# Same-engine ordering in the attention phase: the softmax factors on VectorE and the squared-row scratch on ScalarE

A Trainium2 kernel in raw Bass, reviewed for correctness before it was run.

## The reference

~~~python
import math
import jax, jax.numpy as jnp
from jax import lax
import numpy as np
D_MODEL = 1024
BATCH = 1
SEQ = 2048
DEPTH = 1
HEAD_DIM = 64
DIFF_V_DIM = 2 * HEAD_DIM
DIFF_HEADS = D_MODEL // (2 * DIFF_V_DIM)
SB_HEAD_DIM = HEAD_DIM
SB_HEADS = D_MODEL // (2 * SB_HEAD_DIM)
MIX_WIDTH = DIFF_HEADS * DIFF_V_DIM + SB_HEADS * SB_HEAD_DIM
DIFF_QK = DIFF_HEADS * 2 * HEAD_DIM
DIFF_V = DIFF_HEADS * DIFF_V_DIM
SB_QKV = SB_HEADS * SB_HEAD_DIM
IN_COLS = 2 * DIFF_QK + DIFF_V + 3 * SB_QKV
ROPE_DIM = HEAD_DIM // 4
ROPE_THETA = 500000.0
D_FF = ((8 * D_MODEL // 3 + 255) // 256) * 256
Q_BLOCK = 128
NORM_EPS = 1e-5
kernel_name = "hybrid_diffattn_stickbreaking_swiglu"
def rmsnorm(x, g, eps=NORM_EPS):
    xf = x.astype(jnp.float32)
    y = xf * lax.rsqrt(jnp.mean(xf * xf, axis=-1, keepdims=True) + eps)
    return (y * g.astype(jnp.float32)).astype(x.dtype)
def partial_rope(t, positions):
    half = ROPE_DIM // 2
    inv_freq = ROPE_THETA ** (-jnp.arange(half, dtype=jnp.float32) / half)
    ang = positions.astype(jnp.float32)[..., None] * inv_freq
    cos = jnp.cos(ang)[:, :, None, :]
    sin = jnp.sin(ang)[:, :, None, :]
    tf = t.astype(jnp.float32)
    x1, x2, rest = tf[..., :half], tf[..., half:ROPE_DIM], tf[..., ROPE_DIM:]
    return jnp.concatenate([x1 * cos - x2 * sin, x2 * cos + x1 * sin, rest], axis=-1)
def to_blocks(t):
    b, s = t.shape[:2]
    return t.reshape(b, s // Q_BLOCK, Q_BLOCK, *t.shape[2:]).swapaxes(0, 1)
def from_blocks(t):
    nb, b, qb = t.shape[:3]
    return t.swapaxes(0, 1).reshape(b, nb * qb, *t.shape[3:])
def differential_attention(q, k, v, lam):
    b, s = q.shape[:2]
    scale = HEAD_DIM ** -0.5
    key_idx = jnp.arange(s)
    def block(args):
        qb, i = args
        sc = jnp.einsum('bqhd,bkhd->bhqk', qb, k) * scale
        q_idx = i * Q_BLOCK + jnp.arange(Q_BLOCK)
        causal = key_idx[None, :] <= q_idx[:, None]
        sc = jnp.where(causal, sc, -jnp.inf)
        p = jax.nn.softmax(sc, axis=-1).reshape(b, DIFF_HEADS, 2, Q_BLOCK, s)
        a = p[:, :, 0] - lam * p[:, :, 1]
        return jnp.einsum('bhqk,bkhd->bqhd', a, v)
    out = lax.map(block, (to_blocks(q), jnp.arange(s // Q_BLOCK)))
    return from_blocks(out)
def stick_breaking_attention(q, k, v):
    b, s = q.shape[:2]
    scale = SB_HEAD_DIM ** -0.5
    key_idx = jnp.arange(s)
    def block(args):
        qb, i = args
        z = jnp.einsum('bqhd,bkhd->bhqk', qb, k) * scale
        q_idx = i * Q_BLOCK + jnp.arange(Q_BLOCK)
        strict = key_idx[None, :] < q_idx[:, None]
        log_beta = jax.nn.log_sigmoid(z)
        log_1mb = jnp.where(strict, jax.nn.log_sigmoid(-z), 0.0)
        later = lax.cumsum(log_1mb, axis=3, reverse=True) - log_1mb
        a = jnp.where(strict, jnp.exp(log_beta + later), 0.0)
        return jnp.einsum('bhqk,bkhd->bqhd', a, v)
    out = lax.map(block, (to_blocks(q), jnp.arange(s // Q_BLOCK)))
    return from_blocks(out)
def setup_inputs(seed: int = 0) -> dict:
    key = jax.random.key(seed)
    ks = jax.random.split(key, 18)
    f32 = jnp.float32
    def nrm(k, shape, scale):
        return jax.random.normal(k, shape, f32) * scale
    def gain(k, shape):
        return 1.0 + 0.02 * jax.random.normal(k, shape, f32)
    x = jax.random.normal(ks[0], (BATCH, SEQ, D_MODEL), f32)
    offset = jax.random.randint(ks[1], (BATCH, 1), 0, 1024, dtype=jnp.int32)
    positions = offset + jnp.arange(SEQ, dtype=jnp.int32)[None, :]
    return {
        "x": x,
        "positions": positions,
        "norm_attn_g": gain(ks[2], (DEPTH, D_MODEL)),
        "w_in": nrm(ks[3], (DEPTH, D_MODEL, IN_COLS), D_MODEL ** -0.5),
        "lambda_q1": nrm(ks[4], (DEPTH, HEAD_DIM), 0.1),
        "lambda_k1": nrm(ks[5], (DEPTH, HEAD_DIM), 0.1),
        "lambda_q2": nrm(ks[6], (DEPTH, HEAD_DIM), 0.1),
        "lambda_k2": nrm(ks[7], (DEPTH, HEAD_DIM), 0.1),
        "diff_subln_g": gain(ks[8], (DEPTH, DIFF_V_DIM)),
        "sb_norm_g": gain(ks[9], (DEPTH, SB_HEAD_DIM)),
        "w_out": nrm(ks[10], (DEPTH, MIX_WIDTH, D_MODEL), MIX_WIDTH ** -0.5),
        "norm_ffn_g": gain(ks[11], (DEPTH, D_MODEL)),
        "w_gate": nrm(ks[12], (DEPTH, D_MODEL, D_FF), D_MODEL ** -0.5),
        "w_up": nrm(ks[13], (DEPTH, D_MODEL, D_FF), D_MODEL ** -0.5),
        "w_down": nrm(ks[14], (DEPTH, D_FF, D_MODEL), D_FF ** -0.5),
        "final_norm_g": gain(ks[15], (D_MODEL,)),
    }
def reference(x, positions, norm_attn_g, w_in, lambda_q1, lambda_k1, lambda_q2, lambda_k2,
              diff_subln_g, sb_norm_g, w_out, norm_ffn_g, w_gate, w_up, w_down, final_norm_g):
    b, s, _ = x.shape
    f32 = jnp.float32
    for layer in range(DEPTH):
        lambda_init = 0.8 - 0.6 * math.exp(-0.3 * layer)
        h = rmsnorm(x, norm_attn_g[layer])
        proj = h @ w_in[layer]
        o1 = DIFF_QK
        o2 = o1 + DIFF_QK
        o3 = o2 + DIFF_V
        o4 = o3 + SB_QKV
        o5 = o4 + SB_QKV
        dq = proj[..., :o1].reshape(b, s, 2 * DIFF_HEADS, HEAD_DIM)
        dk = proj[..., o1:o2].reshape(b, s, 2 * DIFF_HEADS, HEAD_DIM)
        dv = proj[..., o2:o3].reshape(b, s, DIFF_HEADS, DIFF_V_DIM).astype(f32)
        dq = partial_rope(dq, positions)
        dk = partial_rope(dk, positions)
        lam = (jnp.exp(jnp.sum(lambda_q1[layer].astype(f32) * lambda_k1[layer].astype(f32)))
               - jnp.exp(jnp.sum(lambda_q2[layer].astype(f32) * lambda_k2[layer].astype(f32)))
               + lambda_init)
        d_out = differential_attention(dq, dk, dv, lam)
        d_out = rmsnorm(d_out, diff_subln_g[layer]) * (1.0 - lambda_init)
        d_out = d_out.reshape(b, s, DIFF_V).astype(x.dtype)
        sq = proj[..., o3:o4].reshape(b, s, SB_HEADS, SB_HEAD_DIM).astype(f32)
        sk = proj[..., o4:o5].reshape(b, s, SB_HEADS, SB_HEAD_DIM).astype(f32)
        sv = proj[..., o5:].reshape(b, s, SB_HEADS, SB_HEAD_DIM).astype(f32)
        s_out = stick_breaking_attention(sq, sk, sv)
        s_out = rmsnorm(s_out, sb_norm_g[layer]).reshape(b, s, SB_QKV).astype(x.dtype)
        mix = jnp.concatenate([d_out, s_out], axis=-1)
        x = x + mix @ w_out[layer]
        h2 = rmsnorm(x, norm_ffn_g[layer])
        x = x + (jax.nn.silu(h2 @ w_gate[layer]) * (h2 @ w_up[layer])) @ w_down[layer]
    return rmsnorm(x, final_norm_g)
_drawn_inputs = setup_inputs
def setup_inputs(seed=0):
    import zlib
    import numpy as np
    out = dict(_drawn_inputs(seed))
    spreads = {}
    factors = {'lambda_k1': 3.969,
     'lambda_q2': 4.241,
     'diff_subln_g': 5.965,
     'sb_norm_g': 4.571,
     'norm_ffn_g': 4.836,
     'final_norm_g': 2.862}
    for name, (base, spread) in spreads.items():
        noise = np.random.default_rng([zlib.crc32(name.encode()), seed]).standard_normal(out[name].shape)
        drawn = base * np.exp(spread * noise) if base else spread * noise
        out[name] = __import__('jax').numpy.asarray(drawn.astype(out[name].dtype))
    for name, factor in factors.items():
        out[name] = (out[name] * factor).astype(out[name].dtype)
    return out
~~~

## The kernel before

This version failed with a data race:

~~~text
RaceCondition: Single-core race (core 0)
WRITE(h_inverse) without proper synchronization with prior op READ(h_inverse) which is DVE instruction #386, but this WRITE is only synchronized with DVE instructions through #383.
Prior Instruction I-11883 : DVE TensorScalarPtr out=[dt.float32@h_more_set+5248:[[6144, 128], [1, 896]]] in=[dt.float32@h_more_set+1152:[[6144, 128], [1, 896]], dt.float32@h_inverse_set+2:[[4, 128], [1, 1]], dt.float32@h_more_set+3200:[[6144, 128], [1, 896]]] op0=AluOpType.mult reverse0=False op1=AluOpType.add reverse1=False apply_transpose=False is_tensor_scalar_addr=False is_scalar_tensor_tensor=True is_tensor_tensor_scan=False negate_second_output=False  update:S[h_d_combined]++1
Current Instruction I-11885 : DVE Reciprocal wait:S[h_d_exped]>=34 out=[dt.float32@h_inverse_set+2:[[4, 128], [1, 2]]] in=[dt.float32@h_both0_set+2:[[4, 128], [1, 2]]]  update:S[h_d_factored]++1
~~~

Parts that the change does not touch are left out, as marked.

~~~python
import math
from contextlib import ExitStack
import numpy as np
import concourse.bass as bass
from concourse import mybir
F32 = mybir.dt.float32
F32R = mybir.dt.float32r
BF16 = mybir.dt.bfloat16
I32 = mybir.dt.int32
ALU = mybir.AluOpType
ACT = mybir.ActivationFunctionType
AX = mybir.AxisListType
ds = bass.ds
P = 128
SEQ = 2048
D_MODEL = 1024
HEAD_DIM = 64
D_FF = 2816
EPS = 1e-5
KC = D_MODEL // P
TOK_TILES = SEQ // P
BLK = 512
BLOCKS = SEQ // BLK
TPB = BLK // P
GROUP = 512
HEADS = GROUP // HEAD_DIM
QK_TILES = GROUP // P
COL = {"dq": 0, "dk": 512, "dv": 1024, "sq": 1536, "sk": 2048, "sv": 2560}
SCALE = HEAD_DIM ** -0.5
LAMBDA_INIT = 0.8 - 0.6 * math.exp(-0.3 * 0)
MAGIC = 1.5 * 2 ** 23
# ... lines 32 to 35 left out
TWO_PI = two_pi_parts()
# ... lines 37 to 39 left out
def phase_norm(nc, x, g_row_dram, ident, hT_hi, hT_lo, w_first, w_first_dram, w_first_loaded):
    ctx = ExitStack()
    with ctx:
        sb = lambda n, s, d=F32: ctx.enter_context(nc.sbuf_tensor(n, s, d))
        sem = lambda n: ctx.enter_context(nc.semaphore(n))
        xt = sb("a_x", [P, TOK_TILES, D_MODEL])
        g_row = sb("a_g", [P, D_MODEL])
        junk = sb("a_junk", [P, D_MODEL])
        sumsq = sb("a_sumsq", [P, TOK_TILES])
        var = sb("a_var", [P, TOK_TILES])
        lnv = sb("a_lnv", [P, TOK_TILES])
        y0 = sb("a_y0", [P, TOK_TILES])
        nt = sb("a_newton", [P, TOK_TILES])
        rstd = sb("a_rstd", [P, TOK_TILES])
        bank = [ctx.enter_context(nc.psum_tensor(f"a_ps{i}", [P, 512], F32)) for i in range(8)]
        x_loaded = [sem(f"a_x_loaded{g}") for g in range(BLOCKS)]
        g_loaded = sem("a_g_loaded")
        squared, var_ready, ln_ready, y0_ready = sem("a_squared"), sem("a_var"), sem("a_ln"), sem("a_y0")
        dve_chain, scaled, turned = sem("a_dve"), sem("a_scaled"), sem("a_turned")
        hi_ready, lo_ready, act_chain = sem("a_hi"), sem("a_lo"), sem("a_act")
# ... lines 60 to 69 left out
        def _(act):
            def stats(g):
                act.wait_ge(x_loaded[g], 16)
                for t in range(g * TPB, (g + 1) * TPB):
                    if t:
                        act.wait_ge(squared, t)
                    act.activation(junk[:], xt[:, t, :], ACT.Square,
                                   accum_out=sumsq[:, t:t + 1]).then_inc(squared, 1)
                own = slice(g * TPB, (g + 1) * TPB)
                act.wait_ge(var_ready, g + 1)
# ... lines 80 to 93 left out
        def _(dve):
# ... lines 95 to 98 left out
            def scale_rows(g):
                own = slice(g * TPB, (g + 1) * TPB)
                dve.wait_ge(squared, (g + 1) * TPB)
                dve.tensor_scalar(var[:, own], sumsq[:, own], 1.0 / D_MODEL, EPS, ALU.mult, ALU.add)\
                   .then_inc(var_ready, 1)
                dve.wait_ge(y0_ready, g + 1)
# ... lines 105 to 124 left out
        def _(pe):
            for t in range(TOK_TILES):
                pe.wait_ge(scaled, t + 1)
                for half in range(2):
# ... lines 129 to 135 left out
QK_ORDER = ["sq", "sk", "dq", "dk"]
PAIRS = QK_TILES // 2
ALL_PAIRS = len(QK_ORDER) * PAIRS
def phase_qk(nc, w_qk, positions, invf_dram, perm_dram, hT_hi, hT_lo, qk_scratch, w_first, w_first_loaded,
             w_v, v_raw, v_loaded):
    ctx = ExitStack()
    with ctx:
        sb = lambda n, s, d=F32: ctx.enter_context(nc.sbuf_tensor(n, s, d))
        sem = lambda n: ctx.enter_context(nc.semaphore(n))
# ... lines 145 to 153 left out
        bank = [ctx.enter_context(nc.psum_tensor(f"b_ps{i}", [P, BLK], F32)) for i in range(BLOCKS)]
        rot_bank = [ctx.enter_context(nc.psum_tensor(f"b_rot{i}", [P, BLK], F32)) for i in range(2)]
# ... lines 156 to 319 left out
V_AHEAD = 3
V_SLOTS = V_AHEAD + 2
def phase_v(nc, w_v, v_raw, v_loaded, w_first, hT_hi, hT_lo, v_scratch):
    ctx = ExitStack()
    with ctx:
        sb = lambda n, s, d=F32: ctx.enter_context(nc.sbuf_tensor(n, s, d))
        sem = lambda n: ctx.enter_context(nc.semaphore(n))
# ... lines 327 to 330 left out
        bank = [ctx.enter_context(nc.psum_tensor(f"c_ps{i}", [P, GROUP], F32)) for i in range(4)]
# ... lines 332 to 337 left out
        def _(sp):
# ... lines 339 to 342 left out
            with sp.Fori(0, 2) as group:
                for t in range(TOK_TILES):
                    sp.wait_ge(copied, group * TOK_TILES + (t + 5))
                    sp.dma_start(v_scratch[ds(group, 1), t * P:(t + 1) * P, :].rearrange("o p n -> (o p) n"),
                                 v_out[:, t % 2, :]).then_inc(stored[t % 2], 16)
            for i in range(2):
                sp.wait_ge(stored[i], 16 + 16 * 2 * TOK_TILES // 2)
        @block.vector
        def _(dve):
# ... lines 352 to 356 left out
        def _(act):
# ... lines 358 to 363 left out
            with act.Fori(0, 2) as group:
                for t in range(TOK_TILES):
                    act.wait_ge(projected, group * TOK_TILES + (t + 1))
                    act.wait_ge(stored[t % 2], group * (16 * TOK_TILES // 2) + 16 * (t // 2 + 1))
                    act.activation(v_out[:, t % 2, :], bank[t % 4][:], ACT.Copy).then_inc(copied, 1)
        @block.tensor
        def _(pe):
            with pe.Fori(0, 2) as group:
                for t in range(TOK_TILES):
                    pe.wait_ge(copied, group * TOK_TILES + (t + 1))
                    for c in range(KC):
                        if t == 0:
                            pe.wait_ge(lo_split, group * KC + (c + 1))
                        for h, w in ((hT_hi, w_hi), (hT_lo, w_hi), (hT_hi, w_lo)):
                            mm = pe.matmul(bank[t % 4][:], h[:, c, t * P:(t + 1) * P],
                                           w[:, ds(group, 1), c, :].rearrange("p o n -> p (o n)"),
                                           start=(c == 0 and h is hT_hi and w is w_hi),
                                           stop=(c == KC - 1 and w is w_lo))
                    mm.then_inc(projected, 1)
CHUNK = 1024
CHUNK_TILES = CHUNK // P
PAIRS_OF_MAPS = 8
DIFF_PAIRS = 4
COLS = 2 * HEAD_DIM
HALF_SEQ = SEQ // 2
LAST_TILE = (TOK_TILES - 1) * P
ROUNDS = [(TOK_TILES - 1, None)] + [(TOK_TILES - 2 - t, t) for t in range(CHUNK_TILES - 1)] + [(CHUNK_TILES - 1, None)]
DIFF_BANKS = [[0, 13, 14, 15], [1, 2, 11, 12], [3, 4, 9, 10], [5, 6, 7, 8]]
STICK_BANKS = [[0, 1, 2, 11, 12, 13, 14, 15], [3, 4, 5, 6, 7, 8, 9, 10]]
def place_of(banks, tile):
    return next((b, tiles.index(tile)) for b, tiles in enumerate(banks) if tile in tiles)
def runs_of(tiles):
    cuts = [0] + [n for n in range(1, len(tiles)) if tiles[n] != tiles[n - 1] + 1] + [len(tiles)]
    return [(a, tiles[a], b - a) for a, b in zip(cuts, cuts[1:])]
def segments(big, small, c):
    if c == 0:
        return [dict(tile=big, key_tile=big + 1 - CHUNK_TILES, tiles=CHUNK_TILES, at=0, two=big >= CHUNK_TILES,
                     opens=True, closes=big < CHUNK_TILES)]
    rest = big + 1 - CHUNK_TILES
    found = [dict(tile=big, key_tile=0, tiles=rest, at=0, two=True, opens=False, closes=True)]
    if small is not None:
        found.append(dict(tile=small, key_tile=0, tiles=small + 1, at=rest, two=False, opens=True, closes=True))
    return found
def cols_of(seg):
    return slice(seg["at"] * P, (seg["at"] + seg["tiles"]) * P)
def score_matmuls(pe, z, q, k, m, segs, ident_bf, mask_bf):
    for bank in range(2):
        for seg in segs:
            a, b = max(seg["at"], 4 * bank), min(seg["at"] + seg["tiles"], 4 * bank + 4)
            if a >= b:
                continue
            first = seg["key_tile"] + a - seg["at"]
            out, keys = z[:, a * P:b * P], k[:, m, first * P:(first + b - a) * P]
            token = slice(seg["tile"] * P, (seg["tile"] + 1) * P)
            pe.matmul(out, q[:, m, 0, token], keys, start=True, stop=False)
            if first + b - a == seg["tile"] + 1:
                pe.matmul(z[:, (b - 1) * P:b * P], ident_bf[:], mask_bf[:], start=False, stop=False)
            mm = pe.matmul(out, q[:, m, 1, token], keys, start=False, stop=True)
    return mm
def phase_attention(nc, qk_scratch, v_scratch, lambdas_dram, g_diff_dram, g_stick_dram, ident, ident_bf, causal, strict,
                    mix_scratch, ffn_ahead, ffn_inputs):
    ctx = ExitStack()
    with ctx:
        sb = lambda n, s, d=F32: ctx.enter_context(nc.sbuf_tensor(n, s, d))
        sem = lambda n: ctx.enter_context(nc.semaphore(n))
        slot_base = nc.sbuf_base
        k_st, q_st, v_sb = [], [], []
        for s in range(2):
            k_st.append(sb(f"h_k{s}", [P, 2, SEQ], F32R))
            q_st.append(sb(f"h_q{s}", [P, 2, 2, SEQ], F32R))
            v_sb.append(sb(f"h_v{s}", [P, TOK_TILES, COLS]))
        F = ffn_ahead(slot_base)
        work = [sb(f"h_work{k}", [P, CHUNK]) for k in range(4)]
        more = sb("h_more", [P, 6 * CHUNK])
        attn_t = [sb(f"h_attn_t{u}", [P, CHUNK]) for u in range(2)]
        heads_out = [sb(f"h_out{s}", [P, TOK_TILES, COLS]) for s in range(2)]
        squares = sb("h_squares", [P, TOK_TILES, HEAD_DIM])
        junk = sb("h_junk", [P, COLS])
        g_diff, g_stick = sb("h_gdiff", [P, GROUP]), sb("h_gstick", [P, GROUP])
        zero = sb("h_zero", [P, 1])
        sumsq, var, rstd, exponent = (sb(f"h_{n}", [P, TOK_TILES]) for n in ("sumsq", "var", "rstd", "exponent"))
        s_sumsq, s_var, s_rstd = (sb(f"h_s{n}", [P, TOK_TILES]) for n in ("sumsq", "var", "rstd"))
        neg_max = [sb(f"h_negmax{r}", [P, 6]) for r in range(2)]
        row_sum = [sb(f"h_sum{r}", [P, 4]) for r in range(2)]
        both = [sb(f"h_both{r}", [P, 4]) for r in range(2)]
        neg_all, shift, weight = sb("h_negall", [P, 2]), sb("h_shift", [P, 4]), sb("h_weight", [P, 4])
        total, inverse, factor = (sb(f"h_{n}", [P, 4]) for n in ("total", "inverse", "factor"))
        neg_lam = sb("h_neglam", [P, 1])
        lambdas, lam_prod = sb("h_lambdas", [P, 4, HEAD_DIM]), sb("h_lamprod", [P, 2, HEAD_DIM])
        lam_dot, lam_exp = sb("h_lamdot", [P, 2]), sb("h_lamexp", [P, 2])
        probs = [[w[:] for w in work], [more[:, k * CHUNK:(k + 1) * CHUNK] for k in range(4)]]
        attn = [more[:, (4 + u) * CHUNK:(5 + u) * CHUNK] for u in range(2)]
        width = [SEQ + 1, HALF_SEQ - P + 1]
        stick = [[more[:, r * width[0]:(r + 1) * width[0]] for r in range(2)],
                 [more[:, 2 * width[0] + r * width[1]:2 * width[0] + (r + 1) * width[1]] for r in range(2)]]
        z = [ctx.enter_context(nc.psum_tensor(f"h_z{s}", [P, CHUNK], F32)) for s in range(2)]
        t_bank = ctx.enter_context(nc.psum_tensor("h_t", [P, CHUNK], F32))
        o_bank = [ctx.enter_context(nc.psum_tensor(f"h_o{s}", [P, GROUP], F32)) for s in range(2)]
        late_keys = [sem(f"h_late_keys{s}") for s in range(2)]
        early_keys = [sem(f"h_early_keys{s}") for s in range(2)]
        values = [sem(f"h_values{s}") for s in range(2)]
        queries = [sem(f"h_queries{s}") for s in range(2)]
        stored = [sem(f"h_stored{s}") for s in range(2)]
        names = ["scored", "maxed", "exped", "shifted", "weighed", "stats_chain", "factored", "scaled", "combined",
                 "transposed", "evacuated", "applied", "lambda_loaded", "lambda_ready", "lambda_chain", "g_loaded",
                 "squared", "pool_chain", "normed"]
        D = {n: sem(f"h_d_{n}") for n in names}
        names = ["scored", "gated", "scanned", "multiplied", "transposed", "evacuated", "applied", "ones_ready",
                 "var_ready", "powered", "norm_chain", "normed"]
        S = {n: sem(f"h_s_{n}") for n in names}
        o_copied = sem("h_o_copied")
        rounds, stats = [], [0, 0, 0]
        for p in range(DIFF_PAIRS):
            for r, (big, small) in enumerate(ROUNDS):
                two = big >= CHUNK_TILES
                rounds.append(dict(p=p, r=r, big=big, small=small, two=two, n=len(rounds), set=len(rounds) % 2,
                                   first_step=stats[0], first_unit=stats[1], twos=stats[2], steps=4 if two else 2,
                                   units=2 if two else 1))
                stats = [stats[0] + (4 if two else 2), stats[1] + (2 if two else 1), stats[2] + two]
        diff_steps, diff_units = stats[0], stats[1]
        units_through = lambda p: sum(R["units"] for R in rounds if R["p"] <= p)
        def step(R, k):
            m, c = divmod(k, 2) if R["two"] else (k, 0)
            return dict(m=m, c=c, g=R["first_step"] + k, z=k % 2, segs=segments(R["big"], R["small"], c))
        def unit(R, u):
            a = R["first_unit"] + u
            return dict(a=a, buf=a % 2, segs=segments(R["big"], R["small"], u), maps=(u, 2 + u) if R["two"] else (0, 1))
        def stat(seg, m, c):
            return 2 * m + c if seg["two"] else 4 + m
        sticks = []
        for p in range(DIFF_PAIRS, PAIRS_OF_MAPS):
            for m in range(2):
                head = 2 * (p - DIFF_PAIRS) + m
                for r, (big, small) in enumerate(ROUNDS):
                    for c in range(2 if big >= CHUNK_TILES else 1):
                        e = len(sticks)
                        sticks.append(dict(p=p, m=m, head=head, r=r, c=c, e=e, z=e % 2, slot=e % 4,
                                           row=(head * len(ROUNDS) + r) % 2, segs=segments(big, small, c),
                                           ends_head=r == len(ROUNDS) - 1,
                                           ends_bank={(4, 1): 0, (8, 0): 1}.get((r, c))))
        steps_through = lambda p: sum(1 for t in sticks if t["p"] <= p)
        head_end = lambda head: max(t["e"] for t in sticks if t["head"] == head)
# ... lines 506 to 520 left out
        def ends(p):
            return len(ROUNDS) * (p + 1) - 1
        def square_time(p, tile):
            return ends(p) + 3 + (tile if p == DIFF_PAIRS - 1 else tile // 2)
        def norm_time(p, quarter):
            return square_time(p, 4 * quarter + 3) + 1
        block = ctx.enter_context(nc.Block())
        @block.sync
        def _(sp):
            def load(p):
                s, rows = p % 2, (p % DIFF_PAIRS) * COLS
                q_row, k_row = (2 * GROUP + rows, 3 * GROUP + rows) if p < DIFF_PAIRS else (rows, GROUP + rows)
                def query(cols):
# ... lines 534 to 539 left out
                def keys(cols):
                    for part in range(2):
                        sp.dma_start(k_st[s][part * HEAD_DIM:(part + 1) * HEAD_DIM, :, cols].bitcast(F32),
                                     qk_scratch[part, k_row:k_row + COLS, cols].rearrange("(m r) t -> r m t", r=HEAD_DIM))\
                          .then_inc(late_keys[s] if cols.start else early_keys[s], 16)
                query(slice(LAST_TILE, SEQ))
                keys(slice(HALF_SEQ, SEQ))
                keys(slice(0, HALF_SEQ))
                query(slice(0, LAST_TILE))
                sp.dma_start(v_sb[s][:], v_scratch[0 if p < DIFF_PAIRS else 1, :, rows:rows + COLS]
                             .rearrange("(k p) n -> p k n", p=P)).then_inc(values[s], 16)
            def store(p):
                if p < DIFF_PAIRS:
                    sp.wait_ge(D["normed"], 4 * (p + 1))
                else:
                    sp.wait_ge(S["normed"], 2 * (p - DIFF_PAIRS + 1))
                sp.dma_start(mix_scratch[:, p * COLS:(p + 1) * COLS].rearrange("(t p) n -> p t n", p=P), heads_out[p % 2][:])\
                  .then_inc(stored[p % 2], 16)
            load(0)
# ... lines 559 to 581 left out
        def _(pe):
# ... lines 583 to 594 left out
            def turn(R, u):
                t = unit(R, u)
                pe.wait_ge(D["combined"], t["a"] + 1)
                pe.wait_ge(D["evacuated"], t["a"])
                for j in range(CHUNK_TILES):
                    mm = pe.transpose(t_bank[:, j * P:(j + 1) * P], attn[t["buf"]][:, j * P:(j + 1) * P], ident[:])
                mm.then_inc(D["transposed"], 1)
            def apply(R, u):
# ... lines 603 to 606 left out
                for seg in t["segs"]:
                    b, at = place_of(DIFF_BANKS, seg["tile"])
                    use = 4 * R["p"] + b
                    if use >= 2 and seg["opens"]:
                        pe.wait_ge(o_copied, use - 1)
                    for j in range(seg["tiles"]):
                        n = seg["at"] + j
                        mm = pe.matmul(o_bank[use % 2][:, at * COLS:(at + 1) * COLS],
                                       attn_t[t["buf"]][:, n * P:(n + 1) * P], v_sb[s][:, seg["key_tile"] + j, :],
                                       start=(seg["opens"] and j == 0),
# ... lines 617 to 633 left out
            def breaking(cur, back3, back4):
# ... lines 635 to 659 left out
                if back4 is not None:
# ... lines 661 to 664 left out
                    for seg in back4["segs"]:
                        b, at = place_of(STICK_BANKS, seg["tile"])
                        use = 4 * DIFF_PAIRS + 2 * back4["head"] + b
                        if seg["opens"]:
# ... lines 669 to 679 left out
        def _(act):
            def exponential(R, k):
                t = step(R, k)
                act.wait_ge(D["maxed"], t["g"] + 1)
                if k == 0 and R["n"] >= 2:
                    before = rounds[R["n"] - 2]
                    act.wait_ge(D["combined"], before["first_unit"] + before["units"])
                for seg in t["segs"]:
                    col = stat(seg, t["m"], t["c"])
                    total_of = row_sum[R["set"]][:, col:col + 1] if seg["two"] else both[R["set"]][:, col - 2:col - 1]
                    done = act.activation(probs[R["set"]][k][:, cols_of(seg)], z[t["z"]][:, cols_of(seg)], ACT.Exp,
                                          bias=neg_max[R["set"]][:, col:col + 1], accum_out=total_of)
                done.then_inc(D["exped"], 1)
            def evacuate(R, u):
                t = unit(R, u)
                act.wait_ge(D["transposed"], t["a"] + 1)
                if t["a"] >= 2:
                    act.wait_ge(D["applied"], t["a"] - 1)
                act.activation(attn_t[t["buf"]][:], t_bank[:], ACT.Copy).then_inc(D["evacuated"], 1)
            def copy_bank(use, out, at, tiles, dim, p):
                if p >= 2:
                    act.wait_ge(stored[p % 2], 16 * (p // 2))
                held = o_bank[use % 2][:].rearrange("p (t d) -> p t d", d=dim)
                for first, tile, n in runs_of(tiles):
                    done = act.activation(out[:, tile:tile + n, at:at + dim], held[:, first:first + n, :], ACT.Copy)
                done.then_inc(o_copied, 1)
            def diff(cur, prev, prev2):
                if prev is not None and prev["two"]:
                    act.wait_ge(D["shifted"], prev["twos"] + 1)
                    act.activation(weight[:], shift[:], ACT.Exp).then_inc(D["weighed"], 1)
                if prev2 is not None:
                    evacuate(prev2, 0)
                if cur is not None:
                    exponential(cur, 0)
                    exponential(cur, 1)
                if prev2 is not None and prev2["two"]:
                    evacuate(prev2, 1)
                if cur is not None and cur["two"]:
                    exponential(cur, 2)
                    exponential(cur, 3)
                if prev2 is not None and prev2["r"] in (2, 4, 6, 8):
                    act.wait_ge(D["applied"], prev2["first_unit"] + prev2["units"])
                    b = prev2["r"] // 2 - 1
                    copy_bank(4 * prev2["p"] + b, heads_out[prev2["p"] % 2], 0, DIFF_BANKS[b], COLS, prev2["p"])
            def breaking(cur, back3, back4):
                if cur is not None:
                    e = cur["e"]
                    act.wait_ge(S["scored"], e + 1)
                    if e >= 4:
                        act.wait_ge(S["transposed"], e - 3)
                    elif e == 0:
                        act.wait_ge(D["combined"], diff_units)
                        act.preload_act_table_set("sigmoid_and_others")
                    act.activation(work[cur["slot"]][:], z[cur["z"]][:], ACT.Sigmoid)
                    act.activation(z[cur["z"]][:], z[cur["z"]][:], ACT.Sigmoid, scale=-1.0).then_inc(S["gated"], 1)
                if back3 is not None:
                    e = back3["e"]
                    act.wait_ge(S["transposed"], e + 1)
                    if e >= 2:
                        act.wait_ge(S["applied"], e - 1)
                    else:
                        act.wait_ge(D["applied"], diff_units)
                    act.activation(attn_t[e % 2][:], t_bank[:], ACT.Copy).then_inc(S["evacuated"], 1)
                if back4 is not None and back4["ends_bank"] is not None:
                    b = back4["ends_bank"]
                    act.wait_ge(S["applied"], back4["e"] + 1)
                    copy_bank(4 * DIFF_PAIRS + 2 * back4["head"] + b, heads_out[back4["p"] % 2], back4["m"] * HEAD_DIM,
                              STICK_BANKS[b], HEAD_DIM, back4["p"])
            def after(now):
                for p in range(DIFF_PAIRS):
                    for tile in range(TOK_TILES):
                        if square_time(p, tile) != now:
                            continue
                        if tile == 0:
                            act.wait_ge(o_copied, 4 * (p + 1))
                        if p:
                            act.wait_ge(D["normed"], 4 * (p - 1) + tile // 4 + 1)
                        act.activation(junk[:], heads_out[p % 2][:, tile, :], ACT.Square, accum_out=sumsq[:, tile:tile + 1])\
                           .then_inc(D["squared"], 1)
            act.preload_act_table_set("natural_log_exp_and_others")
            act.wait_ge(D["lambda_ready"], 1)
            act.activation(lam_exp[:], lam_dot[:], ACT.Exp).then_inc(D["lambda_ready"], 1)
            schedule(diff, breaking, after)
        @block.vector
        def _(dve):
            by_map = lambda t: t[:].rearrange("p (m c) -> p m c", c=2)
            wide = lambda t: t.unsqueeze(2).to_broadcast([P, 2, 2])
            links = [0]
            def chain(instruction):
                links[0] += 1
                link(dve, D["stats_chain"], links[0], instruction)
            def maximum(R, k):
                t = step(R, k)
                dve.wait_ge(D["scored"], t["g"] + 1)
                for seg in t["segs"]:
                    col = stat(seg, t["m"], t["c"])
                    done = dve.tensor_reduce(neg_max[R["set"]][:, col:col + 1], z[t["z"]][:, cols_of(seg)], AX.X, ALU.max,
                                             negate=True)
                done.then_inc(D["maxed"], 1)
            def shifts(R):
                least = neg_max[R["set"]][:, 0:4]
                dve.wait_ge(D["maxed"], R["first_step"] + 4)
                chain(dve.tensor_tensor(neg_all[:], least[:, 0:4:2], least[:, 1:4:2], ALU.min))
                dve.tensor_tensor(by_map(shift), wide(neg_all[:]), least.rearrange("p (m c) -> p m c", c=2), ALU.subtract)\
                   .then_inc(D["shifted"], 1)
            def factors(R):
                sums = both[R["set"]]
                dve.wait_ge(D["exped"], R["first_step"] + R["steps"])
                if not R["two"]:
                    dve.reciprocal(inverse[:, 2:4], sums[:, 2:4]).then_inc(D["factored"], 1)
                    return
                dve.wait_ge(D["weighed"], R["twos"] + 1)
                chain(dve.tensor_tensor(total[:], row_sum[R["set"]][:], weight[:], ALU.mult))
                chain(dve.tensor_tensor(sums[:, 0:2], total[:, 0:4:2], total[:, 1:4:2], ALU.add))
                used = slice(0, 4 if R["small"] is not None else 2)
                chain(dve.reciprocal(inverse[:, used], sums[:, used]))
                dve.tensor_tensor(by_map(factor), by_map(weight), wide(inverse[:, 0:2]), ALU.mult)\
                   .then_inc(D["factored"], 1)
            def combine(R, u):
                t = unit(R, u)
                one, other = t["maps"]
                dve.wait_ge(D["scaled"], t["a"] + 1)
                if t["a"] >= 2:
                    dve.wait_ge(D["transposed"], t["a"] - 1)
                for seg in t["segs"]:
                    cols = cols_of(seg)
                    by = factor[:, one:one + 1] if seg["two"] else inverse[:, 2:3]
                    done = dve.scalar_tensor_tensor(out=attn[t["buf"]][:, cols], in0=probs[R["set"]][one][:, cols], scalar=by,
                                                    in1=probs[R["set"]][other][:, cols], op0=ALU.mult, op1=ALU.add)
                done.then_inc(D["combined"], 1)
            def diff(cur, prev, prev2):
                if prev is not None:
                    factors(prev)
                if cur is not None:
                    maximum(cur, 0)
                    maximum(cur, 1)
                if prev is not None:
                    for u in range(prev["units"]):
                        combine(prev, u)
                if cur is not None and cur["two"]:
                    maximum(cur, 2)
                    maximum(cur, 3)
                    shifts(cur)
            def norm(head, stage):
                p, m = DIFF_PAIRS + head // 2, head % 2
                own = heads_out[p % 2][:, :, m * HEAD_DIM:(m + 1) * HEAD_DIM]
                rows = s_rstd[:].unsqueeze(2).to_broadcast([P, TOK_TILES, HEAD_DIM])
                gain = g_stick[:, 0:HEAD_DIM].unsqueeze(1).to_broadcast([P, TOK_TILES, HEAD_DIM])
                if stage == 0:
                    dve.wait_ge(o_copied, 4 * DIFF_PAIRS + 2 * head + 2)
                    link(dve, S["norm_chain"], 4 * head + 1, dve.tensor_tensor(squares[:], own, own, ALU.mult))
                elif stage == 1:
                    link(dve, S["norm_chain"], 4 * head + 2, dve.tensor_reduce(s_sumsq[:], squares[:], AX.X, ALU.add))
                    dve.tensor_scalar(s_var[:], s_sumsq[:], 1.0 / HEAD_DIM, EPS, ALU.mult, ALU.add)\
                       .then_inc(S["var_ready"], 1)
                elif stage == 2:
                    dve.wait_ge(S["powered"], head + 1)
                    link(dve, S["norm_chain"], 4 * head + 3, dve.tensor_tensor(squares[:], own, rows, ALU.mult))
                else:
                    link(dve, S["norm_chain"], 4 * head + 4, dve.tensor_tensor(own, squares[:], gain, ALU.mult))
                    dve.sem_inc(S["normed"], 1)
            def breaking(cur, back3, back4):
                if cur is None:
                    return
                e = cur["e"]
                if e == 0:
                    dve.wait_ge(D["transposed"], diff_units)
                    for r in range(2):
                        for kind, end in ((0, SEQ), (1, HALF_SEQ - P)):
                            dve.memset(stick[kind][r][:, end:end + 1], 1.0).then_inc(S["ones_ready"], 1)
                    dve.memset(zero[:], 0.0).then_inc(S["ones_ready"], 1)
                    dve.wait_ge(S["ones_ready"], 5)
                dve.wait_ge(S["gated"], e + 1)
# ... lines 853 to 881 left out
        def _(pool):
# ... lines 883 to 898 left out
            def normalize(p, quarter):
                own = slice(4 * quarter, 4 * quarter + 4)
                part = heads_out[p % 2][:, own, :]
                pool.wait_ge(D["squared"], TOK_TILES * p + 4 * quarter + 4)
                chain(pool.tensor_tensor(part, part, g_diff[:].rearrange("p (t d) -> p t d", d=COLS), ALU.mult))
                chain(pool.tensor_scalar(var[:, own], sumsq[:, own], 1.0 / COLS, EPS, ALU.mult, ALU.add))
                chain(pool.tensor_tensor(rstd[:, own], var[:, own], exponent[:, own], ALU.pow))
                pool.tensor_tensor(part, part, rstd[:, own].unsqueeze(2).to_broadcast([P, 4, COLS]), ALU.mult)\
                    .then_inc(D["normed"], 1)
            def breaking(cur, back3, back4):
# ... lines 909 to 933 left out
FT = D_FF // P
OUT_ITEMS = 2 * KC // 2
GATE_ITEM = OUT_ITEMS
DOWN_ITEM = OUT_ITEMS + 2 * FT
ITEMS = DOWN_ITEM + 2 * FT // 2
HALF = D_MODEL // 2
MIX_AHEAD = D_MODEL - COLS
AHEAD_BYTES = (2 * D_MODEL + 2 * TPB * D_MODEL + D_MODEL + KC) * 4
def ahead_buffers(nc, ctx, base):
# ... lines 943 to 947 left out
    F = dict(w_raw=[put(f"wraw{s}", [P, D_MODEL]) for s in range(2)], natural=put("natural", [P, TPB, D_MODEL]),
             x_in=put("xin", [P, TPB, D_MODEL]), g_final=put("gfinal", [P, D_MODEL]), g_ffn=put("gffn", [P, KC]),
             w_loaded=[ctx.enter_context(nc.semaphore(f"f_w_loaded{s}")) for s in range(2)])
    F.update({n: ctx.enter_context(nc.semaphore("f_" + n)) for n in ("consts", "mix_loaded", "mix_tail", "x_loaded")})
# ... lines 952 to 960 left out
def phase_ffn(nc, F, x, mix_scratch, w_stream, ident, out):
    assert ITEMS % 2 == 0 and FT % 2 == 0
    ctx = ExitStack()
    with ctx:
        sb = lambda n, s, d=F32: ctx.enter_context(nc.sbuf_tensor(n, s, d))
        sem = lambda n: ctx.enter_context(nc.semaphore(n))
# ... lines 967 to 974 left out
        gated = sb("f_gated", [P, 2, BLK])
        sumsq, var, rstd, exponent = (sb(f"f_{n}", [P, TPB]) for n in ("sumsq", "var", "rstd", "exponent"))
        bank = [ctx.enter_context(nc.psum_tensor(f"f_ps{i}", [P, BLK], F32)) for i in range(8)]
        names = ["mix_turned", "mix_hi", "mix_lo", "hi_split", "lo_split",
                 "multiplied", "x1_half", "squared", "var_ready", "powered", "scaled", "h2_turned", "h2_hi",
                 "h2_lo", "silued", "producted", "act_hi", "act_lo", "x2_half", "final", "stored", "pool_chain"]
        S = {n: sem(f"f_{n}") for n in names}
# ... lines 982 to 1026 left out
        def _(act):
# ... lines 1028 to 1032 left out
            def squares(b, which, source, t):
                act.wait_ge(S[source], b * (2 * TPB) + (TPB + t + 1))
                if which or t or not is_first(b):
                    act.wait_ge(S["squared"], b * (2 * TPB) + (which * TPB + t))
                act.activation(junk, x_sum[:, t, :], ACT.Square, accum_out=sumsq[:, t:t + 1])\
                   .then_inc(S["squared"], 1)
            def project(b):
                for k in range(KC):
# ... lines 1041 to 1047 left out
                for t in range(TPB):
                    squares(b, 0, "x1_half", t)
            junk = act_hi[:, 0:2, :].rearrange("p a n -> p (a n)")
            act.preload_act_table_set("silu_and_others")
            split_hi(0, 0)
# ... lines 1053 to 1085 left out
        def _(dve):
# ... lines 1087 to 1096 left out
            def variance(b, which):
                dve.wait_ge(S["squared"], b * (2 * TPB) + (which + 1) * TPB)
                if which or not is_first(b):
                    dve.wait_ge(S["powered"], b * 2 + which)
                dve.tensor_scalar(var[:], sumsq[:], 1.0 / D_MODEL, EPS, ALU.mult, ALU.add).then_inc(S["var_ready"], 1)
                dve.wait_ge(S["powered"], b * 2 + (which + 1))
            def scale_out(b):
# ... lines 1104 to 1226 left out
def build_program(nc, D, out):
    qk_scratch = nc.dram_tensor("qk_scratch", [2, len(QK_ORDER) * GROUP, SEQ], F32).ap()
    v_scratch = nc.dram_tensor("v_scratch", [2, SEQ, GROUP], F32).ap()
    mix_scratch = nc.dram_tensor("mix_scratch", [SEQ, D_MODEL], F32).ap()
    ctx = ExitStack()
    with ctx:
        sb = lambda n, s, d=F32: ctx.enter_context(nc.sbuf_tensor(n, s, d))
        ident = sb("ident_sb", [P, P])
        loaded, cast = ctx.enter_context(nc.semaphore("m_loaded")), ctx.enter_context(nc.semaphore("m_cast"))
        with nc.sbuf_tensor("hT_hi", [P, KC, SEQ], F32R) as hT_hi, nc.sbuf_tensor("hT_lo", [P, KC, SEQ], F32R) as hT_lo:
# ... lines 1237 to 1241 left out
            with ExitStack() as ahead:
                w_first = ahead.enter_context(nc.sbuf_tensor("w_first", [P, KC, P], F32))
                w_first_loaded = ahead.enter_context(nc.semaphore("w_first_loaded"))
                phase_norm(nc, D["x"], D["g_attn"][0].partition_broadcast(P), ident, hT_hi, hT_lo,
                           w_first, D["w_qk"][0], w_first_loaded)
                v_raw = [ahead.enter_context(nc.sbuf_tensor(f"v_raw{s}", [P, GROUP], F32)) for s in range(V_AHEAD)]
                v_loaded = [ahead.enter_context(nc.semaphore(f"v_loaded{s}")) for s in range(V_AHEAD)]
# ... lines 1249 to 1251 left out
        with ExitStack() as masks:
            small = lambda n, d: masks.enter_context(nc.sbuf_tensor(n, [P, P], d))
# ... lines 1254 to 1278 left out
def host_arrays(x, positions, norm_attn_g, w_in, lambda_q1, lambda_k1, lambda_q2, lambda_k2, diff_subln_g,
# ... lines 1280 to 1300 left out
    return dict(
        x=x[0], positions=positions, g_attn=norm_attn_g, w_qk=w_qk, w_v=w_v, w_stream=w_stream,
        lambdas=np.concatenate([lambda_q1, lambda_k1, lambda_q2, lambda_k2]),
        g_diff=np.tile(diff_subln_g, (1, GROUP // (2 * HEAD_DIM))), g_stick=np.tile(sb_norm_g, (1, HEADS)),
# ... lines 1305 to 1308 left out
def kernel(**inputs):
# ... lines 1310 to 1313 left out
    dram = {n: nc.dram_tensor("in_" + n, a.shape, mybir.dt.from_np(a.dtype), kind="ExternalInput").ap() for n, a in arrays.items()}
    out = nc.dram_tensor("out", [SEQ, D_MODEL], F32, kind="ExternalOutput").ap()
# ... lines 1316 to 1319 left out
~~~

## The change

The change orders reuse of two small buffers inside the merged attention phase. Before VectorE recomputes the reciprocal and weight factors for a round, it waits on its own `combined` count, so that every earlier combine has finished reading `inverse` and `factor`. The throwaway output of the ScalarE square pass becomes two alternating rows. Each square waits for the one two places back, so consecutive squares can still overlap.

~~~diff
--- before.py
+++ after.py
@@ -437,9 +437,9 @@
         more = sb("h_more", [P, 6 * CHUNK])
         attn_t = [sb(f"h_attn_t{u}", [P, CHUNK]) for u in range(2)]
         heads_out = [sb(f"h_out{s}", [P, TOK_TILES, COLS]) for s in range(2)]
         squares = sb("h_squares", [P, TOK_TILES, HEAD_DIM])
-        junk = sb("h_junk", [P, COLS])
+        junk = sb("h_junk", [P, 2, COLS])
         g_diff, g_stick = sb("h_gdiff", [P, GROUP]), sb("h_gstick", [P, GROUP])
         zero = sb("h_zero", [P, 1])
         sumsq, var, rstd, exponent = (sb(f"h_{n}", [P, TOK_TILES]) for n in ("sumsq", "var", "rstd", "exponent"))
         s_sumsq, s_var, s_rstd = (sb(f"h_s{n}", [P, TOK_TILES]) for n in ("sumsq", "var", "rstd"))
@@ -753,9 +753,11 @@
                         if tile == 0:
                             act.wait_ge(o_copied, 4 * (p + 1))
                         if p:
                             act.wait_ge(D["normed"], 4 * (p - 1) + tile // 4 + 1)
-                        act.activation(junk[:], heads_out[p % 2][:, tile, :], ACT.Square, accum_out=sumsq[:, tile:tile + 1])\
+                        if TOK_TILES * p + tile >= 2:
+                            act.wait_ge(D["squared"], TOK_TILES * p + tile - 1)
+                        act.activation(junk[:, tile % 2, :], heads_out[p % 2][:, tile, :], ACT.Square, accum_out=sumsq[:, tile:tile + 1])\
                            .then_inc(D["squared"], 1)
             act.preload_act_table_set("natural_log_exp_and_others")
             act.wait_ge(D["lambda_ready"], 1)
             act.activation(lam_exp[:], lam_dot[:], ACT.Exp).then_inc(D["lambda_ready"], 1)
@@ -784,8 +786,10 @@
                    .then_inc(D["shifted"], 1)
             def factors(R):
                 sums = both[R["set"]]
                 dve.wait_ge(D["exped"], R["first_step"] + R["steps"])
+                if R["n"]:
+                    dve.wait_ge(D["combined"], R["first_unit"])
                 if not R["two"]:
                     dve.reciprocal(inverse[:, 2:4], sums[:, 2:4]).then_inc(D["factored"], 1)
                     return
                 dve.wait_ge(D["weighed"], R["twos"] + 1)
~~~

## The check

The check is the build for the chip, then a run in the instruction-level simulator with its race detector on. The run must end, and the outputs must be finite and agree with the reference within bounds. The ways it can end:

A. it passes
B. a data race: two accesses to the same memory (SBUF, PSUM or DRAM) that nothing orders, a PSUM bank conflict among them
C. a semaphore race: a wait that different increments can meet, or an increment or clear that is not ordered with a wait and can change what the wait sees
D. deadlock or hang: instructions wait on each other for ever, whether the build finds the cycle, the simulator stops, or the run times out
E. NaN or inf turns up in an output or on the way
F. wrong values: finite, but they differ from the reference by more than the check allows
G. a read of memory that was never written or still holds another tile's data, or an access out of bounds
H. the build refuses the kernel: no space, an operand or instruction that the hardware rules do not allow, or a check of the builder such as low-precision accumulation
I. the chip stops the program with an error

## The review, before the run

**The reported race.** The wait `exped >= 34` belongs to round 8: eight two-chunk rounds of 4 steps plus one of 2 make 34. That round takes the short path and writes `inverse[:, 2:4]` at once. Its exped wait reaches DVE only through `maximum(8, 1)`, while the three combine instructions of round 7 come later. The last of them reads `inverse[:, 2:3]`.

The new `dve.wait_ge(D["combined"], R["first_unit"])` asks for 16 in round 8. `combine` increments once per unit, on the last segment, so 16 is reached exactly when round 7 unit 1 ends. The first segment is an earlier instruction of the same queue and is covered. Two-chunk rounds were already covered by their `chain` links.

**Can the new wait hang?** `diff` runs `factors(prev)` before `combine(prev)`. All units below `first_unit` were combined in earlier calls on the same queue. Only DVE increments `combined`, up to 4 × 17 = 68. Safe.

**Pool reads of `inverse` and `factor`.** `combine` waits `scaled >= a+1` for each unit before the next `factors`, so Pool is finished. The non-two read of `inverse` in `combine` is ordered through factored and scaled, assuming the unshown Pool code waits on `factored`.

**`junk`.** Square number i = 16p + tile writes slot `tile % 2`. Since 16p is even, that slot was last written by i−2, whose increment brought `squared` to i−1. The wait is for `TOK_TILES * p + tile - 1` = i−1. For p=1, tile 0 it is 15, and tile 14 of p=0 supplies the 15th. Call order is monotone: p=2 squares run at times 29–36 and p=3 at 38–53. Safe.

**`sumsq`, `var`, `rstd`.** ACT waits `normed >= 4(p-1) + tile//4 + 1` before overwriting a column Pool used. Pool's next `rstd` write is ordered through `squared` by the same path. Safe.

**Other statistics.**
- `neg_max`, `shift`, `neg_all`: `factors(R-1)` waits on `exped` and `weighed` before reuse. Safe.
- `weight`: `shifted` for round R follows `factors(R-1)` on DVE. Safe.
- `row_sum`, `both`, `probs`: `exponential` waits for `combined` of round R−2 at k=0. Safe.
- `attn`, `t_bank`, `attn_t`: the transposed, evacuated and applied waits match a−1, a and a−1.
- `heads_out`: `copy_bank` waits `stored >= 16*(p//2)`, and the squares wait `o_copied >= 4(p+1)`.

**Transition to the stick heads.** The memsets in `more` wait `transposed >= diff_units`, which follows the last combine. Column 2048 lies in `probs[1][2]`, whose last reader is round 33. Safe. In `norm`, `link` on stage 3 protects `squares` for the next head.

**Space and shape.** `junk` grows by 512 bytes per partition. The attention tensors, identity and masks total about 193,000 bytes. The Trainium skill's SBUF page gives about 208 KiB usable. `junk[:, tile % 2, :]` has the same shape as its source row.

**Numerics.** The chunk merge (`shift` ≤ 0, `factor = weight * inverse`) is unchanged. `junk` is never read.

**Least trusted place.** In `breaking`, ACT runs `act.activation(work[cur["slot"]][:], z[cur["z"]][:], ACT.Sigmoid)` and then writes the same `z` in place, with no wait between. The detector has just reported a same-engine write after read on DVE, where the read was a pointer scalar and the patterns differed. Here both are full streams over one identical pattern.

The earlier run stopped before this code, so no line closes the question. In favour, the surrounding stick code links its same-engine hazards carefully, including the reuse of `squares`, and this adjacent pair would be hard to overlook. Later rounds, the unshown Pool and DVE stick code and the FFN phase were also not reached by the failed run.

Chances: A 0.62, B 0.26, C 0.01, D 0.03, E 0.01, F 0.04, G 0.01, H 0.01, I 0.01.

Forecast: A

## The result

The version passed the check. It also gave the right result on a Trainium2 chip.

## Why

**The reported race.** The earlier run names the pair.

The read I-11883 has its output at `h_more+5248` with width 896. That is `attn[1]` from column 128. Its inputs at 1152 and 3200 are `probs[1][1]` and `probs[1][3]` from column 128. So it is the small segment of unit 1 in a round with `set` 1 and one chunk tile left over for `big`, which is `big=8, small=6`, round 7. Its scalar is `inverse[:, 2:3]`.

The write waits `exped >= 34`, which is 8 × 4 + 2, so it is round 8. There `R["two"]` is false and `factors` goes straight to `dve.reciprocal(inverse[:, 2:4], sums[:, 2:4])`. In code order `maximum(8, 0)` and `maximum(8, 1)` come before `combine(7, ...)`. The exped count therefore says nothing about that combine. The tool agrees: it sees order through DVE #383, while the read is #386.

**What orders it now.** `dve.wait_ge(D["combined"], R["first_unit"])` asks for 16. Rounds 0 to 7 have two units each, and `combine` increments once per unit, on the last segment. The 16th increment is attached to I-11883 itself, whose line shows `update:S[h_d_combined]++1`. A wait for 15 would have left the same read open.

**Why it does not hang.** The holder, `combine(R-1, ...)`, stands in the previous `diff` call. The waiter, `factors(R)`, stands in the next call and after it in the DVE queue. Waiting for `first_unit + units` instead would name `combine(R, ...)`, which stands later in the same queue, and DVE would stop for ever.

**Two-chunk rounds.** `inverse` is also rewritten there, but behind two `chain` steps. The earlier run reported nothing on `inverse` before round 8, although rounds 1 to 6 also read `inverse[:, 2:3]` for a small segment. That fits the `chain` links covering this path.

**`junk`.** Square i = 16p + tile writes row `tile % 2`. Because 16 is even, row parity carries over from one pair to the next, and the last user of the row is square i−2. Its increment makes `squared` i−1, exactly the value in ScalarE's own wait, `act.wait_ge(D["squared"], TOK_TILES * p + tile - 1)`. With the old single row, the same wait would leave square i−1 unordered. A wait for i+1 would be met only by the square itself and would hang.

**The in-place Sigmoid pair.** ACT reads `z` into `work`, then overwrites `z` with `scale=-1.0`, with no wait between the two. The earlier run never reached this code. The passing run did, and the detector accepted it.

**Numerics.** Neither edit changes an operand that feeds a result: no printed line reads `junk`, and the other additions are waits.

**Not settled.** The two edits were made together. The squares of the first pair start at schedule time 11, after the reported stop, so whether the old single-row `junk` would have been reported was not run. The rule by which the detector accepts the Sigmoid pair is not shown either. The definition of `link` and the Pool code that waits on `factored` are taken on the strength of the pass.

## On a chip

This version also gave the right result on a Trainium2 chip, so here the question is answered for that run. In general a matching simulator result alone leaves same-engine timing open: the Trainium skill's page "VectorE: DVE Perf Modes" reports that consecutive DVE instructions without a semaphore gave stale per-partition scalars on silicon. One correct chip run does not measure how much margin a missing wait would have had.

## The review in hindsight

The forecast was right. The deciding step was to place the reported wait in a trip: "The wait `exped >= 34` belongs to round 8", followed by the count of 16 combined units and the observation that all of them lie in earlier `diff` calls. That showed the new wait to be reachable and enough for the reported pair. The `junk` count, with the parity of 16 across pairs, was also worked out with numbers.

One step was weak. For the Sigmoid pair on `z` the review argued that it "would be hard to overlook". That is an argument from care elsewhere, not from a line of code, and the review said itself that no line closes the question. Only the run closed it. The 0.26 left on B was a fair price for that.

## What to carry to other kernels

When a race is reported on a small statistics buffer, find the branch that skips the usual links: here only the short path wrote `inverse` without a `chain` step before it. Wait on the count of the last reader, work out that count at the reported trip, and, where that reader runs on the same engine, check that the increments needed stand earlier in the waiting engine's own queue. Check readers on other engines separately. For a scratch buffer with alternating rows, check that the row parity holds where the outer loop steps, and that the wait names the previous user of the same row.
